# A change to a kernel

A Trainium2 kernel in raw Bass. Each change is traced through the code before it is run; then its result is given, and at the end why.

## The inputs

From the reference program:

~~~python
D_MODEL = 1024
BATCH = 1
SEQ = 512
DEPTH = 1
MEM_LEN = 256
RET_HEADS = 4
RET_HEAD_DIM = 128
RET_WIDTH = RET_HEADS * RET_HEAD_DIM
DIFF_HEADS = 4
DIFF_HALF_DIM = 64
DIFF_V_DIM = 2 * DIFF_HALF_DIM
DIFF_WIDTH = DIFF_HEADS * DIFF_V_DIM
MIX_WIDTH = RET_WIDTH + DIFF_WIDTH
IN_COLS = 4 * RET_WIDTH + 3 * DIFF_WIDTH
MEM_HEADS = 4
MEM_HEAD_DIM = D_MODEL // MEM_HEADS
D_FF = 2816
CHUNK = 128
Q_BLOCK = 128
EPS = 1e-6
NEG_BIG = -1e30
NEG_INF = -1e30
BIG = 1e30
NSA_HEADS = 16
NSA_GROUPS = 4
NSA_HPG = NSA_HEADS // NSA_GROUPS
NSA_DH = 64
NSA_SCALE = NSA_DH ** -0.5
CMP_BLOCK = 32
CMP_STRIDE = 16
CMP_HIDDEN = 128
SEL_BLOCK = 64
SEL_TOPK = 16
N_LOCAL_FORCED = 2
WINDOW = 512
SEL_QBLOCK = 32
WIN_QBLOCK = 128
ML_HEADS = 4
ML_DH = 128
ML_CHUNK = 64
CONV_WIDTH = 4
MEM_DH = 128
MEM_SCALE = MEM_DH ** -0.5
D_FF_2 = -(-8 * D_MODEL // (3 * 256)) * 256
N_BRANCH = 3
NSA_Q = NSA_HEADS * NSA_DH
NSA_KV = NSA_GROUPS * NSA_DH
ML_W = ML_HEADS * ML_DH
def setup_inputs(seed=0):
    out = dict(first_inputs(seed))
    for name, value in second_inputs(seed + 1).items():
        if name != "x":
            out[name + "_2"] = value
    return out
def setup_inputs(seed=0):
    import zlib
    import numpy as np
    out = dict(_drawn_inputs(seed))
    spreads = {}
    factors = {'norm_ffn1': 3.304,
     'ret_norm': 5.545,
     'diff_q_norm': 4.184,
     'diff_k_norm': 4.155,
     'diff_norm': 3.497,
     'norm_mem_q': 8.0,
     'norm_mem_kv': 8.0,
     'mem_q_norm': 8.0,
     'mem_k_norm': 8.0,
     'norm_ffn2': 6.054,
     'cmp_pe_k_2': 64.0,
     'ml_conv_b_2': 28.545,
     'g_mem_2': 5.377,
     'cmp_w1_k_2': 5.018,
     'cmp_w2_k_2': 5.064,
     'cmp_pe_v_2': 8.0,
     'ml_head_g_2': 8.0}
    for name, (base, spread) in spreads.items():
        noise = np.random.default_rng([zlib.crc32(name.encode()), seed]).standard_normal(out[name].shape)
        drawn = base * np.exp(spread * noise) if base else spread * noise
        out[name] = __import__('jax').numpy.asarray(drawn.astype(out[name].dtype))
    for name, factor in factors.items():
        out[name] = (out[name] * factor).astype(out[name].dtype)
    return out
~~~

## The kernel

This version passes the check below. Parts that the changes do not touch are left out, as marked.

~~~python
from contextlib import ExitStack, contextmanager
import numpy as np
import concourse.bass as bass
from concourse import mybir
F32 = mybir.dt.float32
F32R = mybir.dt.float32r
ACT = mybir.ActivationFunctionType
ALU = mybir.AluOpType
AX = mybir.AxisListType
P = 128
D = 1024
T = 512
M = 256
KD = D // P
TT = T // P
MT = M // P
FF = 2816
KF = FF // P
EPS = 1e-6
# ... lines 20 to 25 stand in the diff
RING = 4
DOWN = (8, 8, 6)
G_FFN1, G_MIX, G_MEMQ, G_MEMKV, G_FFN2, G_OUT, G_PRE2, G_MEM2, G_POST2, G_PREF2, G_POSTF2 = range(0, 88, 8)
C_RET, C_DQ, C_DK, C_DN = 88, 89, 90, 91
C_MQ, C_MK = 92, 94
C_LAM = 96
C_HEAD = 100
C_HEADN = 11
C_GATEB = C_HEAD + HEADS * C_HEADN
C_PE = C_GATEB + 8
NPAR = C_PE + CMP_L
K_ID, K_ONE, K_BLK = 0, 128, 256
# ... lines 38 to 56 left out
RET = dict(products=4, splits=4, highs=4, free0=2, free1=1, free2=1, strips=1, scores=4, free4=2, free5=2, outs=1, free7=1,
           stats=2, free3=2, sqs=1, rcp=1, rinv=1, dve=1, cats=1)
LAM = dict(stats=1, free3=1, dve=3)
DIFF = dict(products=3, splits=3, highs=3, free0=1, free1=1, free2=1, strips=1, stats=3, free3=3, sqs=3, rcp=3, rinv=3,
            scores=8, free4=4, free5=4, negmax=8, exps=8, dve=16, probs=4, turned=4, free6=4,
            outs=1, free7=1, cats=1)
MEM1 = dict(products=6, splits=2, highs=2, free0=2, free1=1, free2=1, stats=2, free3=2, sqs=2, rcp=2, rinv=2,
            scores=4, free4=2, free5=2, negmax=4, exps=4, dve=4, probs=4, turned=4, free6=4,
            outs=2, free7=2)
NJ = 32
CMP = dict(products=4, splits=4, highs=4, free0=2, free1=2, dve=2, acts=2, stats=2, free3=2, turned=2, free6=2)
# ... lines 68 to 74 stand in the diff
MEM2 = dict(products=3, splits=1, highs=1, free0=1, free1=1, free2=1, scores=4, free4=2, free5=2, negmax=4, exps=4,
            dve=4, probs=4, turned=4, free6=4, outs=1, free7=1)
MERGE = dict(products=6, splits=3, highs=3, free0=3, free1=3, dve=2)
STREAM = [
    (KF // 2, FFN_UP, [8] * 4), (2, FFN_DOWN, [*DOWN] * 4),
    (HEADS, RET, [8] * 4), (HEADS, DIFF, [8] * 3), (2, OUT_X, [8] * 4),
    (HEADS, MEM1, [8] * 6), (2, OUT_X, [8] * 4),
    (KF // 2, FFN_UP, [8] * 4), (2, FFN_DOWN, [*DOWN] * 4),
    (1, CMP, [8] * 4), (GROUPS, NSA, [8] * 4), (HEADS, ML, [8] * 4), (HEADS, MEM2, [8] * 3),
# ... lines 84 to 95 left out
    def at(self, name, more=0):
        value = self.base.get(name, 0) + more
        if self.turn is not None and self.events.get(name, 0):
            value = self.turn * self.events[name] + value
        return value
    def past(self, events, turns=1):
# ... lines 102 to 106 left out
    def turns(self, engine, turns, events):
        with engine.Fori(0, turns) as i:
            self.turn = i
            self.events = {**events, **{f"loads{s}": k for s, k in slot_loads(events)}}
            yield i
        self.turn, self.events = None, {}
        self.past(events, turns)
def build(nc, xT, memT, mem2T, par, con, tab, headtab, w8, w6, w4, gatew, cmpw1, cmpw2, outT):
    with ExitStack() as ctx:
        def sb(name, *shape):
            return ctx.enter_context(nc.sbuf_tensor(name, [P, *shape], F32))
# ... lines 118 to 121 left out
        bank = [ctx.enter_context(nc.psum_tensor(f"bank{b}", [P, 512], F32)) for b in range(8)]
        x = sb("x", KD, T)
        hhi, hlo = sbr("hhi", KD, T), sbr("hlo", KD, T)
        hid = sb("hid", KF, T)
        big = sb("big", KD * T)
        memh = sb("memh", KD, M)
        slot = [sb(f"slot{s}", KD, P) for s in range(RING)]
        slot += [hid[:, t:t + 2, :].rearrange("p a (b c) -> p (a b) c", c=P) for t in (16, 20)]
        parts = [sbr(f"parts{s}", 2, KD, P) for s in range(2)]
# ... lines 131 to 137 stand in the diff
        rinv = sb("rinv", T)
        silu = sb("silu", 3, T)
        qs = sb("qs", 2, T)
        ks = sb("ks", 2, T)
        vs = sb("vs", T)
        PT = sb("PT", TT, T)
        sc = sb("sc", 2, T)
        ex = sb("ex", 3, T)
        lanes = sb("lanes", 64)
        hp = sb("hp", 16)
        gates = sb("gates", TT, 48)
# ... lines 149 to 151 left out
        acol = sb("acol", HEADS, TT)
# ... lines 153 to 160 left out
        h32 = hid[:, 8:16, :]
        strip = hid[:, 19, :]
        sqh = silu[:, 1:3, :]
        PTc = o_sb[:, 1, :]
        exs = [ex[:, 0, :], ex[:, 1, :], ex[:, 2, :], o_sb[:, 0, :]]
        kvc = hid[:, 8:13, :]
# ... lines 167 to 172 stand in the diff
        ident, ones, blocks64 = consts[:, K_ID:K_ID + P], consts[:, K_ONE:K_ONE + P], consts[:, K_BLK:K_BLK + P]
        negmax, esum = lanes[:, 0:2], lanes[:, 4:8]
        nlam, dn_gain, rsm = lanes[:, 8:9], lanes[:, 9:10], lanes[:, 10:14]
        pebias = lanes[:, 14:16]
# ... lines 177 to 191 left out
        free = [sem(f"bank{b}_free") for b in range(8)]
        products = sem("panel_products")
        stats = sem("sums_over_partitions")
        scores = sem("scores_made")
        turned = sem("probs_turned")
        outs = sem("attention_out")
        gates_made = sem("gates_made")
        rcp = sem("reciprocal_mean_square")
        h32s = sem("h_tiles")
        hlos = sem("h_low_parts")
# ... lines 202 to 205 left out
        cats = sem("head_outputs")
# ... lines 207 to 212 left out
        hhis = sem("h_high_parts")
        exps = sem("exponentials")
        convs = sem("conv_silus")
        acts = sem("scalar_steps")
# ... lines 217 to 220 left out
        heads = sem("head_tables")
# ... lines 222 to 224 left out
        def _(sp):
# ... lines 226 to 229 left out
            for phase, (turns, events, ktiles) in enumerate(STREAM):
# ... lines 231 to 233 left out
                if phase == 0:
                    for j in range(c):
                        sp.dma_start(slot[j][:, 0:8, :], w8[j]).then_inc(loaded[j], 16)
# ... lines 237 to 256 left out
        def _(pool):
            n = Counts()
            for z in (pc[:, :, :], nought):
                last = pool.memset(z, 0.0)
            last.then_inc(zeros_set, 1)
            def clear_sum(stat):
                pool.wait_ge(stats, n.at("stats", stat))
# ... lines 264 to 287 left out
            def split_turns(turns, events, panels, last=None, between=None):
                with n.turns(pool, turns, events) as i:
                    for nth, j in enumerate(panels):
                        split(nth, j, "act" if last is None else last[nth] if nth < 2 else panels[nth - 2] + 1)
                        if nth == 1 and between is not None:
                            between(i)
# ... lines 294 to 333 left out
            pool.wait_ge(free[3], n.at("free3"))
            pool.wait_ge(free[6], n.at("free6"))
            def group_gates(i):
                pool.wait_ge(outs, n.at("outs"))
                pool.wait_ge(probs, n.at("probs"))
                pool.wait_ge(acts, n.at("acts"))
                pool.tensor_copy(kc2[:, :], kc_all.rearrange("p (g b) -> p g b", g=GROUPS)[:, bass.ds(i, 1), :].rearrange("p a b -> p (a b)"))
                pool.tensor_copy(vb[:, :, :].rearrange("p a b -> p (a b)"),
                                 vb_all[:, bass.ds(i, 1), :].rearrange("p a b -> p (a b)"))
# ... lines 343 to 354 stand in the diff
            cleared_before_turns()
            sum_in_turns(2, OUT_Z, 4)
            sum_tiles(1)
# ... lines 358 to 361 left out
        def _(pe):
            n = Counts()
            def panel(j, out, moving, stationary_tokens=False, k0=0, ks_=KD, start=True, stop=True, load=1):
                pe.wait_ge(loaded[j], 16 * n.at(f"loads{j}", load))
# ... lines 366 to 375 left out
            def h_panel(nth, out, stationary_tokens=False, ready=None, between=None):
                high, low = (parts[nth % 2][:, c, :, :] for c in range(2))
                pe.wait_ge(splits, n.at("splits", nth + 1))
                if stationary_tokens:
                    for t in range(TT):
                        tokens = slice(t * P, (t + 1) * P)
                        if t >= 1 and between is not None:
                            between(t)
                        for k in range(KD):
                            pe.matmul(out(t), hhi[:, k, tokens], high[:, k, :], start=(k == 0), stop=False)
                            pe.matmul(out(t), hhi[:, k, tokens], low[:, k, :], start=False, stop=False)
                            mm = pe.matmul(out(t), hlo[:, k, tokens], high[:, k, :], start=False, stop=(k == KD - 1))
                else:
                    for k in range(KD):
                        if ready is not None:
                            pe.wait_ge(hhis, ready - KD + k + 1)
                        pe.matmul(out, high[:, k, :], hhi[:, k, :], start=(k == 0), stop=False)
                        pe.matmul(out, low[:, k, :], hhi[:, k, :], start=False, stop=False)
                    if between is not None:
                        between()
                    for k in range(KD):
                        if ready is not None:
                            pe.wait_ge(hlos, ready - KD + k + 1)
                        mm = pe.matmul(out, high[:, k, :], hlo[:, k, :], start=False, stop=(k == KD - 1))
                mm.then_inc(products, 1)
            def emptied(b, more=0):
                pe.wait_ge(free[b], n.at(f"free{b}", more))
            def stat(k, matrix, *sources):
# ... lines 404 to 408 left out
                mm.then_inc(stats, 1)
# ... lines 410 to 427 left out
            def out_product(events, moving, ready_sem, ready, ktiles=(KD,)):
# ... lines 429 to 477 left out
            def retention_turn(tails):
# ... lines 479 to 496 left out
                mm.then_inc(outs, 1)
# ... lines 498 to 500 left out
            pe.matmul(bank[3][:, 0:2], ones[0:64, :], lprod[0:64, :], start=True, stop=True).then_inc(stats, 1)
# ... lines 502 to 508 left out
            with n.turns(pe, HEADS, DIFF):
# ... lines 510 to 528 left out
                causal_out(bank[7], lambda j: vs[:, j * P:(j + 1) * P]).then_inc(outs, 1)
# ... lines 530 to 535 left out
            with n.turns(pe, HEADS, MEM1):
# ... lines 537 to 561 left out
                for c in range(2):
                    emptied(7, c)
                    for j in range(MT):
                        mm = pe.matmul(bank[7][:, :], vs[:, j * M + c * P:j * M + (c + 1) * P], PT[:, j, :],
                                       start=(j == 0), stop=(j == MT - 1))
                    mm.then_inc(outs, 1)
            out_product(OUT_X, hid, free[7], n.at("free7"))
            norm()
            n.past(NORM)
            ffn(FFN_DOWN, True)
            norm()
# ... lines 573 to 588 stand in the diff
                mm = pe.matmul(bank[3][0:4, t * P:T], lf[:, 1, t, :], tables[:, K_CUM:K_CUM + T - t * P],
                               start=(t == 0), stop=(t == TT - 1))
            mm.then_inc(stats, 1)
            emptied(6)
            for t in range(TT):
                pe.matmul(bank[6][0:4, t * P:T], lf[:, 2, t, :], tables[:, K_CUM:K_CUM + T - t * P],
                          start=(t == 0), stop=False)
            for t in range(TT):
# ... lines 597 to 602 stand in the diff
                mm = pe.matmul(bank[3][:, 4 * t:4 * t + 4], rows[0:4, 0, t * P:(t + 1) * P], ident[0:4, 0:4],
# ... lines 604 to 612 stand in the diff
            width = (GROUPS + 1) * CMP_N
            for row, b, done in ((slice(0, 64), 3, stats), (slice(64, P), 6, turned)):
                emptied(b)
                for l in range(CMP_L):
                    mm = pe.matmul(bank[b][:, 0:width].rearrange("p (g b) -> p g b", b=CMP_N), w1c[row, l, :],
                                   kvc[row, :, l:l + CMP_S * (CMP_N - 1) + 1:CMP_S],
# ... lines 619 to 621 left out
            pe.matmul(bank[3][:, 0:GROUPS * CMP_N], w2[:, 0:P], hidk, start=True, stop=True).then_inc(stats, 1)
# ... lines 623 to 626 left out
            mm.then_inc(turned, 1)
# ... lines 628 to 636 left out
            def turn_compressed(i):
                pe.wait_ge(probs, n.at("probs", i + 1))
                emptied(6, i)
                pe.transpose(bank[6][:, 0:P], pc[:, :, :].rearrange("p a b -> p (a b)"), ident).then_inc(turned, 1)
            def first_compressed():
                emptied(0, 1)
                emptied(1, 1)
                pe.wait_ge(heads, n.at("heads", 1))
# ... lines 645 to 649 left out
            with n.turns(pe, GROUPS, NSA):
# ... lines 651 to 660 left out
                for s in range(NJ + 4):
# ... lines 662 to 672 left out
                    if s >= 4 and (s - 4) % 4 == 3:
# ... lines 674 to 682 left out
                        if head % 2 == 1 and br == 1:
                            mm.then_inc(outs, 1)
# ... lines 685 to 687 left out
            pe.wait_ge(acts, n.at("acts"))
            for s in range(8):
                scores_of(s, [ident[0:4, s % 4:s % 4 + 1].to_broadcast([4, P])],
# ... lines 691 to 693 left out
                pe.wait_ge(sqs, n.at("sqs"))
                stat(-1, ones, sqh[:, 0, :])
            def mlstm_turn(tails):
                emptied(0)
# ... lines 698 to 707 stand in the diff
                emptied(6)
                for j in range(TT + 1):
                    if j < TT:
                        scores_of(j, [ks[:, 0, j * P:(j + 1) * P]], [qs[:, 0, j * P:T]], T - j * P)
                    if j >= 1:
                        a = j - 1
                        emptied(4 + a % 2, a // 2 + 1)
                        mm = pe.matmul(bank[7][:, a * P:T], vs[:, a * P:j * P], PT[:, a, a * P:T],
                                       start=(a == 0), stop=(j == TT))
                        if j == TT:
                            mm.then_inc(outs, 1)
                        mm = pe.matmul(bank[6][:, a * P:T], ones, PT[:, a, a * P:T],
                                       start=(a == 0), stop=(j == TT))
                mm.then_inc(turned, 1)
            turns_with_tails(HEADS, ML, mlstm_turn, (normed_sum,))
            pe.wait_ge(mems, n.at("mems"))
            with n.turns(pe, HEADS, MEM2):
# ... lines 725 to 743 left out
                mm.then_inc(outs, 1)
            branches_done = (n.at("cats"), n.at("free7"))
            with n.turns(pe, KD, MERGE):
                for j, (k0, kt) in enumerate(((0, 8), (8, 4), (12, 4))):
# ... lines 748 to 750 left out
                    pe.wait_ge(cats, branches_done[0])
# ... lines 752 to 762 left out
        def _(act):
            n = Counts()
            act.dma_start(params[:, :], par).then_inc(params_loaded, 16)
# ... lines 766 to 769 left out
            act.dma_start(gate_w[:, :, :], gatew).then_inc(cmp_loaded, 16)
# ... lines 771 to 779 left out
            def head_square(k, half, source, read):
                act.wait_ge(stats, n.at("stats", read))
                act.activation(sqh[:, half, 0:source.shape[1]], source, ACT.Square).then_inc(sqs, 1)
            def copy(out, source, b, scale=1.0):
                act.activation(out, source, ACT.Copy, scale=scale).then_inc(free[b], 1)
# ... lines 785 to 796 left out
            def high_part(nth, j, product, load=1):
                act.wait_ge(loaded[j], 16 * n.at(f"loads{j}", load))
                if product is not None:
                    act.wait_ge(products, n.at("products", product))
                act.activation(parts[nth % 2][:, 0, :, :], slot[j][:, 0:KD, :], ACT.Copy).then_inc(highs, 1)
# ... lines 802 to 839 left out
            def place_turned(k, i, blocks):
                act.wait_ge(turned, n.at("turned", k + 1))
# ... lines 842 to 850 left out
            def load_strip(i):
                act.wait_ge(cats, n.at("cats"))
                act.dma_start(strip[:, :], headtab[bass.ds(i, 1)].rearrange("a p t -> p (a t)")).then_inc(strips, 16)
            with n.turns(act, HEADS, RET) as i:
# ... lines 855 to 860 left out
                act.wait_ge(cats, n.at("cats"))
                act.activation(silu[:, 0, :], bank[0][:, :], ACT.Silu).then_inc(free[0], 1)
                act.wait_ge(outs, n.at("outs", 1))
                copy(o_sb[:, 0, :], bank[7][:, :], 7)
                act.wait_ge(free[3], n.at("free3", 1))
                head_square(0, 0, o_sb[:, 1, :], 1)
                root(0)
            act.wait_ge(stats, n.at("stats", 1))
            act.activation(le, bank[3][:, 0:2], ACT.Exp).then_inc(free[3], 1)
            n.past(LAM)
            with n.turns(act, HEADS, DIFF) as i:
# ... lines 872 to 885 left out
                act.wait_ge(outs, n.at("outs", 1))
# ... lines 887 to 891 left out
            with n.turns(act, HEADS, MEM1) as i:
                act.wait_ge(products, n.at("products", 2))
                act.wait_ge(stats, n.at("stats"))
                act.activation(sqh[:, 0, :], bank[0][:, :], ACT.Square).then_inc(sqs, 1)
                root(0)
                for c in range(2):
                    act.wait_ge(products, n.at("products", c + 3))
                    act.wait_ge(stats, n.at("stats", 1))
# ... lines 900 to 909 left out
                for c in range(2):
                    act.wait_ge(outs, n.at("outs", c + 1))
# ... lines 912 to 917 left out
            root(0)
            for k in range(KD):
                act.wait_ge(xs, n.at("xs", k + 1))
# ... lines 921 to 928 stand in the diff
            act.wait_ge(acts, 2)
# ... lines 930 to 941 stand in the diff
            act.wait_ge(acts, n.at("acts", 1))
            act.activation(hidk, bank[3][:, 0:all_n], ACT.Silu, bias=pebias[:, 0:1]).then_inc(free[3], 1)
            act.wait_ge(turned, n.at("turned", 1))
            act.activation(pebias[:, 1:2], bank[6][:, bias_at:bias_at + 1], ACT.Copy).then_inc(acts, 1)
            act.wait_ge(acts, n.at("acts", 2))
            act.wait_ge(dves, n.at("dve", 2))
            for a in range(4):
                mm = act.activation(hidv[:, :, a, 0:CMP_N], bank[6][:, 0:all_n].rearrange("p (g b) -> p g b", g=GROUPS),
                                    ACT.Silu, bias=pebias[:, 1:2])
            mm.then_inc(free[6], 1)
            act.wait_ge(stats, n.at("stats", 2))
# ... lines 953 to 955 left out
            with n.turns(act, GROUPS, NSA) as i:
# ... lines 957 to 965 left out
                def place_compressed(s):
                    act.wait_ge(turned, n.at("turned", s + 1))
# ... lines 968 to 972 left out
                act.wait_ge(free[3], n.at("free3", 1))
# ... lines 974 to 980 left out
                for s in range(NJ + 3):
# ... lines 982 to 991 left out
                    if s >= 4 and (s - 4) % 16 == 15:
                        pair = (s - 4) // 16
                        act.wait_ge(outs, n.at("outs", pair + 1))
                        copy(hid[:, bass.ds(i * 2 + pair, 1), :].rearrange("p a t -> p (a t)"), bank[7][:, :], 7)
                act.wait_ge(outs, n.at("outs", 2))
                copy(hid[:, bass.ds(i * 2 + 1, 1), :].rearrange("p a t -> p (a t)"), bank[7][:, :], 7)
            for s in range(8):
                act.wait_ge(scores, n.at("scores", s + 1))
                copy((negM if s < 4 else emb)[:, s % 4, :], bank[4 + s % 2][:, :], 4 + s % 2,
                     -1.0 if s < 4 else 1.0)
# ... lines 1002 to 1008 stand in the diff
                for c, dst in ((0, qs), (1, ks)):
# ... lines 1010 to 1019 stand in the diff
                act.wait_ge(turned, n.at("turned", 1))
                act.activation(var[:, :], bank[6][:, :], ACT.Abs).then_inc(free[6], 1)
                act.wait_ge(free[7], n.at("free7", 1))
                head_square(0, 0, o_sb[:, 0, :], 0)
                root(0)
            with n.turns(act, HEADS, MEM2) as i:
                act.wait_ge(products, n.at("products", 1))
                copy(qs[:, 0, :], bank[0][:, :], 0, P ** -0.5)
                act.wait_ge(products, n.at("products", 2))
                copy(ks[:, 0, 0:M], bank[1][:, 0:M], 1)
                act.wait_ge(products, n.at("products", 3))
                copy(vs[:, 0:MT * P], bank[2][:, 0:MT * P], 2)
                for s in range(TT + 2):
                    if s < TT:
                        exponential(s, M)
                    if s >= 2:
# ... lines 1036 to 1050 stand in the diff
            for k in range(KD):
                act.wait_ge(xs, n.at("xs", k + 1))
                square(k, k % 2, x[:, k, :])
            n.past(ADD_Z)
# ... lines 1055 to 1061 left out
        def _(dve):
            n = Counts()
            def reciprocal_mean(k, r, scale, eps, width=T):
                dve.wait_ge(stats, n.at("stats", k + 1))
                dve.tensor_scalar(var[:, 0:width], bank[3][:, 0:width], scale, eps, ALU.mult, ALU.add).then_inc(free[3], 1)
                dve.wait_ge(free[3], n.at("free3", k + 1))
# ... lines 1068 to 1071 left out
            def apply_norm(g):
                for k in range(KD + 2):
                    if k < KD:
                        scaled(h32[:, k, :], x[:, k, :], params[:, g + k:g + k + 1]).then_inc(h32s, 1)
                    if k >= 2:
                        a = k - 2
                        dve.wait_ge(hhis, n.at("hhis", a + 1))
                        dve.tensor_tensor(hlo[:, a, :], h32[:, a, :], hhi[:, a, :].bitcast(F32),
                                          ALU.subtract).then_inc(hlos, 1)
# ... lines 1081 to 1086 left out
            def ffn_up():
                with n.turns(dve, KF // 2, FFN_UP) as i:
                    for u in range(2):
                        dve.wait_ge(free[0], n.at("free0", u + 1))
                        dve.wait_ge(products, n.at("products", 2 * u + 2))
                        dve.tensor_tensor(tile(hid, i * 2 + u), silu[:, u, :], bank[1][:, :],
                                          ALU.mult).then_inc(free[1], 1)
            def norm_memory(g):
                reciprocal_mean(0, 0, 1.0 / D, EPS, M)
                for k in range(KD):
                    last = scaled(memh[:, k, :], memh[:, k, :], params[:, g + k:g + k + 1], M)
                last.then_inc(mems, 1)
                n.past(MEM_NORM)
            def ffn_down():
                n.past(CLEAR)
                with n.turns(dve, 2, FFN_DOWN) as i:
                    for u in range(4):
                        dve.wait_ge(products, n.at("products", len(DOWN) * (u + 1)))
                        dve.scalar_tensor_tensor(tile(x, i * 4 + u), bank[u % 2][:, :], 0.5, tile(x, i * 4 + u),
                                                 ALU.mult, ALU.add).then_inc(xs, 1)
# ... lines 1107 to 1113 left out
            def masked_scores(k, width, mask, b_more=0, s_more=0):
# ... lines 1115 to 1120 left out
                dve.tensor_scalar(negmax[:, k % 2:k % 2 + 1], maxs[:, k % 2:k % 2 + 1], -1.0, None,
                                  ALU.mult).then_inc(negmaxs, 1)
            def normalise(k, width, gate=None, d_more=0, e_more=0, buffers=(ex[:, 0, :], ex[:, 1, :], ex[:, 2, :])):
# ... lines 1124 to 1129 left out
                if gate is None:
                    dve.tensor_scalar(e, e, r, None, ALU.mult).then_inc(probs, 1)
# ... lines 1132 to 1145 left out
            with n.turns(dve, HEADS, RET) as i:
# ... lines 1147 to 1149 left out
                for j in range(TT):
                    b = 4 + j % 2
                    dve.wait_ge(scores, n.at("scores", j + 1))
                    dve.tensor_tensor(PT[:, j, j * P:T], bank[b][:, 0:T - j * P], strip[:, 0:T - j * P],
                                      ALU.mult).then_inc(free[b], 1)
                dve.wait_ge(stats, n.at("stats", 1))
                dve.wait_ge(free[7], n.at("free7", 1))
                dve.scalar_tensor_tensor(o_sb[:, 1, :], bank[3][:, :], -1.0 / P, o_sb[:, 0, :],
                                         ALU.mult, ALU.add).then_inc(free[3], 1)
                reciprocal_mean(1, 0, 1.0 / P, EPS)
                scaled(o_sb[:, 1, :], o_sb[:, 1, :], params[:, C_RET:C_RET + 1]).then_inc(dves, 1)
                dve.wait_ge(dves, n.at("dve", 1))
                dve.wait_ge(free[0], n.at("free0", 2))
                dve.tensor_tensor(tile(hid, i), o_sb[:, 1, :], silu[:, 0, :], ALU.mult).then_inc(cats, 1)
            dve.tensor_tensor(lprod[0:64, :], params[0:64, C_LAM:C_LAM + 2], params[0:64, C_LAM + 2:C_LAM + 4],
                              ALU.mult).then_inc(dves, 1)
            dve.tensor_scalar(dn_gain, params[:, C_DN:C_DN + 1], 1.0 - LAM_INIT, None, ALU.mult).then_inc(dves, 1)
            dve.wait_ge(free[3], n.at("free3", 1))
# ... lines 1168 to 1170 left out
            with n.turns(dve, HEADS, DIFF) as i:
                reciprocal_mean(0, 0, 1.0, 64 * EPS)
                scaled(qs[:, 0, :], bank[0][:, :], params[:, C_DQ:C_DQ + 1]).then_inc(free[0], 1)
                reciprocal_mean(1, 1, 1.0 / 64, EPS)
                scaled(ks[:, 0, :], bank[1][:, :], params[:, C_DK:C_DK + 1]).then_inc(free[1], 1)
                dve.wait_ge(strips, 16 * n.at("strips", 1))
                for s in range(8 + 1):
# ... lines 1178 to 1180 left out
                    if s >= 1:
# ... lines 1182 to 1187 left out
                        if m == 0:
                            dve.tensor_scalar(e, e, r, None, ALU.mult).then_inc(dves, 1)
                        else:
                            dve.tensor_scalar(r, r, nlam, None, ALU.mult).then_inc(dves, 1)
                            dve.wait_ge(dves, n.at("dve", 2 * a + 2))
                            dve.scalar_tensor_tensor(o_sb[:, row % 2, 0:width], e, r, ex[:, (a - 1) % 3, 0:width],
                                                     ALU.mult, ALU.add).then_inc(probs, 1)
                reciprocal_mean(2, 2, 1.0 / P, EPS)
                scaled(tile(hid, i + HEADS), bank[7][:, :], dn_gain).then_inc(free[7], 1)
                dve.wait_ge(free[7], n.at("free7", 1))
                dve.tensor_copy(lanes[:, 40:41], lanes[:, 8:9]).then_inc(cats, 1)
            out_x()
            norm(G_MEMQ)
            with n.turns(dve, HEADS, MEM1):
                reciprocal_mean(0, 0, 1.0 / M, EPS, M)
                for c in range(2):
                    last = scaled(ks[:, c, 0:M], bank[0][:, c * M:(c + 1) * M], params[:, C_MK + c:C_MK + c + 1], M)
                last.then_inc(free[0], 1)
                reciprocal_mean(1, 1, 1.0, M * EPS)
                for c in range(2):
                    scaled(qs[:, c, :], bank[1 + c][:, :], params[:, C_MQ + c:C_MQ + c + 1]).then_inc(free[1 + c], 1)
# ... lines 1209 to 1219 left out
            reciprocal_mean(0, 0, 1.0 / D, EPS)
            for k in range(KD):
                scaled(x[:, k, :], x[:, k, :], params[:, G_OUT + k:G_OUT + k + 1]).then_inc(xs, 1)
# ... lines 1223 to 1229 stand in the diff
            dve.wait_ge(free[2], n.at("free2", 1))
            dve.tensor_scalar(lf[:, 0, :, :], ifp[:, :, 4:8], 0.0, None, ALU.min).then_inc(dves, 1)
            dve.wait_ge(dves, n.at("dve", 1))
            dve.wait_ge(acts, 4)
            dve.tensor_tensor(lf[:, 1, :, :], lf[:, 0, :, :], lf[:, 3, :, :], ALU.subtract).then_inc(dves, 1)
            dve.tensor_tensor(lf[:, 2, :, :], lf[:, 3, :, :], lf[:, 0, :, :], ALU.subtract).then_inc(dves, 1)
            dve.wait_ge(turned, n.at("turned", 1))
            dve.tensor_copy(rows[0:4, 0, :], bank[6][0:4, :]).then_inc(free[6], 1)
            dve.wait_ge(free[6], n.at("free6", 1))
# ... lines 1239 to 1241 left out
            dve.wait_ge(stats, n.at("stats", 1))
            dve.tensor_tensor(rows[0:4, 2, :], bank[3][0:4, :], rows[0:4, 1, :], ALU.add).then_inc(free[3], 1)
            dve.wait_ge(stats, n.at("stats", 2))
            dve.tensor_copy(acol[:, :, :], bank[3][:, 0:16].rearrange("p (t h) -> p h t", t=TT)).then_inc(free[3], 1)
            n.past(GATES)
            dve.wait_ge(gates_made, 1)
            dve.tensor_copy(kvc[:, GROUPS, 0:CMP_L], params[:, C_PE:C_PE + CMP_L]).then_inc(dves, 1)
# ... lines 1249 to 1251 left out
            dve.wait_ge(turned, n.at("turned", 2))
            for a in range(4):
                rows_a, at = slice(32 * a, 32 * a + 32), a // 2 * P + 64 * (a % 2)
                last = dve.tensor_copy(vb_all[rows_a, :, at:at + 64],
                                       bank[6][rows_a, 0:GROUPS * 64].rearrange("p (g b) -> p g b", g=GROUPS))
            last.then_inc(free[6], 1)
            n.past(CMP)
            with n.turns(dve, GROUPS, NSA):
                dve.wait_ge(heads, n.at("heads", 1))
# ... lines 1261 to 1278 left out
                def back(s):
# ... lines 1280 to 1289 left out
                    if s >= 1:
                        dve.wait_ge(turned, n.at("turned", s))
                    dve.tensor_tensor(pc[:, :, 0:CMP_N], e4, cgate.unsqueeze(2).to_broadcast([P, 4, CMP_N]),
                                      ALU.mult).then_inc(probs, 1)
# ... lines 1294 to 1305 left out
                        head, br, row = a // 8, a // 4 % 2, a % 4
                        normalise(a, (row + 1) * P, ggate[:, row, head * 3 + 1 + br:head * 3 + 2 + br], 20, 4, exs)
            n.past(SPREAD)
# ... lines 1309 to 1314 stand in the diff
                    y = o_sb[:, c, :]
                    for tap in range(4):
                        w = hp[:, 4 * c + tap:4 * c + tap + 1]
                        if tap == 0:
                            dve.tensor_scalar(y, xp[:, c, 0:T], w, None, ALU.mult).then_inc(dves, 1)
                        else:
                            dve.wait_ge(dves, n.at("dve", 4 * c + tap))
                            dve.scalar_tensor_tensor(y, xp[:, c, tap:tap + T], w, y, ALU.mult, ALU.add).then_inc(dves, 1)
# ... lines 1323 to 1327 left out
                for j in range(TT):
# ... lines 1329 to 1331 left out
                    dve.scalar_tensor_tensor(PT[:, j, j * P:T], bank[b][:, 0:w], P ** -0.5, hid[:, 18 + j, 0:w],
                                             ALU.mult, ALU.mult).then_inc(free[b], 1)
                dve.wait_ge(free[6], n.at("free6", 1))
# ... lines 1335 to 1338 left out
                dve.wait_ge(outs, n.at("outs", 1))
                dve.tensor_tensor(o_sb[:, 0, :], bank[7][:, :], var[:, :], ALU.mult).then_inc(free[7], 1)
                reciprocal_mean(0, 0, 1.0 / P, EPS)
                scaled(o_sb[:, 1, :], o_sb[:, 0, :], hp[:, 10:11]).then_inc(dves, 1)
                dve.wait_ge(dves, n.at("dve", 15))
                dve.wait_ge(free[0], n.at("free0", 2))
                dve.tensor_tensor(tile(hid, i + 8), o_sb[:, 1, :], silu[:, 0, :], ALU.mult).then_inc(cats, 1)
# ... lines 1346 to 1351 left out
            with n.turns(dve, KD, MERGE) as i:
                for j in range(3):
                    dve.wait_ge(free[0], n.at("free0", j + 1))
                    dve.wait_ge(products, n.at("products", 2 * j + 2))
                    dve.tensor_tensor(ex[:, j, :], silu[:, j, :], bank[1][:, :], ALU.mult).then_inc(free[1], 1)
                    if j == 1:
                        dve.wait_ge(free[1], n.at("free1", 2))
                        dve.tensor_tensor(sc[:, 0, :], ex[:, 0, :], ex[:, 1, :], ALU.add).then_inc(dves, 1)
                dve.wait_ge(free[1], n.at("free1", 3))
                dve.wait_ge(dves, n.at("dve", 1))
                dve.tensor_tensor(tile(big8, i), sc[:, 0, :], ex[:, 2, :], ALU.add).then_inc(dves, 1)
            def add_z(z, g, events):
                reciprocal_mean(0, 0, 1.0 / D, EPS)
                for k in range(KD + 1):
                    if k < KD:
                        scaled(z[:, k, :], z[:, k, :], params[:, g + k:g + k + 1]).then_inc(dves, 1)
# ... lines 1368 to 1380 left out
def _panels(np_, w, cols, k0=0, k1=None):
    w = w[k0:k1]
    a = w.reshape(w.shape[0] // P, P, w.shape[1])
    return [np_.ascontiguousarray(a[:, :, c].transpose(1, 0, 2)) for c in cols]
# ... lines 1385 to 1400 left out
    for hd in range(HEADS):
# ... lines 1402 to 1408 left out
def kernel(**inputs):
# ... lines 1410 to 1413 left out
    I = {k: _np.asarray(v) for k, v in inputs.items()}
    def W(name):
        return I[name][0]
    def cols(start, width=P):
        return slice(start, start + width)
    def two(a, b, width=64):
        return _np.r_[a:a + width, b:b + width]
    w8, w6, w4 = [], [], []
# ... lines 1422 to 1431 left out
    win = W("w_in")
    for hd in range(HEADS):
        w8.extend(_panels(_np, win, [cols(b * 512 + hd * P) for b in range(4)]))
    for hd in range(HEADS):
        w8.extend(_panels(_np, win, [cols(2048 + b * 512 + hd * P) for b in range(3)]))
    w8.extend(_panels(_np, W("w_out"), [cols(m * P) for m in range(KD)]))
    for hd in range(HEADS):
# ... lines 1439 to 1443 left out
    win = W("w_in_2")
# ... lines 1445 to 1447 left out
    w8.extend(_panels(_np, win, [two(kv(0, g), kv(1, g)) for g in range(GROUPS)]))
    for g in range(GROUPS):
        w8.extend(_panels(_np, win, [cols(g * 256), cols(g * 256 + P), two(kv(2, g), kv(4, g)),
                                     two(kv(3, g), kv(5, g))]))
    ml0 = 1024 + 1536 + 48
    if0 = ml0 + 1536
    o0 = if0 + 8
# ... lines 1455 to 1462 stand in the diff
        w8.extend(_panels(_np, mkv, [cols(hd * P), cols(512 + hd * P)]))
    for m in range(KD):
        w8.extend(_panels(_np, win, [cols(gm0 + m * P)]))
        w8.extend(_panels(_np, W("w_proj_nsa_2"), [cols(m * P)]))
        w8.extend(_panels(_np, win, [cols(gm0 + D + m * P)]))
        w4.extend(_panels(_np, W("w_proj_ml_2"), [cols(m * P)]))
        w8.extend(_panels(_np, win, [cols(gm0 + 2 * D + m * P)]))
        w4.extend(_panels(_np, W("w_proj_mem_2"), [cols(m * P)]))
# ... lines 1471 to 1483 left out
    for hd in range(HEADS):
# ... lines 1485 to 1504 left out
~~~

## The check

Each version is built for the chip and then run in the instruction-level simulator with its race detector on. The run must end, and the outputs must be finite and agree with the reference within bounds. A version can fail by a data race, a semaphore race, a deadlock, NaN or inf, wrong values, a read of memory that it has not written, or a refusal by the build. The simulator fills memory that was never written with NaN and refuses most reads of bytes that still belong to an earlier tile.

## Change 1, to the kernel above

~~~diff
--- before.py
+++ after.py
@@ -20,6 +20,7 @@
 NEG = -1e30
 HEADS = 4
 CMP_L, CMP_S, CMP_N = 32, 16, 31
+GATE_COLS = 56
 GROUPS = 4
 LAM_INIT = 0.2
 SLOTS = 6
@@ -68,7 +69,7 @@
 NSA = dict(products=4, splits=4, highs=4, free0=1, free1=1, free2=1, free3=1, heads=1, twins=1,
            scores=8 + NJ, free4=4 + NJ // 2, free5=4 + NJ // 2, cmps=4, negmax=NJ, exps=4 + NJ,
            dve=20 + NJ, probs=4 + NJ, turned=4 + NJ, free6=4 + NJ, outs=2, free7=2)
-GATES = dict(gates=1, acts=5, free2=1, dve=4, stats=2, free3=2, turned=1, free6=1)
+GATES = dict(outs=1, free7=1, gates=1, acts=5, free2=1, dve=4, stats=2, free3=2, turned=1, free6=1)
 SPREAD = dict(scores=8, free4=4, free5=4)
 ML = dict(products=4, splits=4, highs=4, free0=2, free1=1, free2=1, heads=1, dve=15, convs=2, exps=4, scores=4, free4=2,
           free5=2, outs=1, turned=1, free6=1, free7=1, sqs=1, stats=1, free3=1, rcp=1, rinv=1, cats=1)
@@ -131,7 +132,7 @@
         params = sb("params", NPAR)
         consts = sb("consts", K_BASE)
         tables = sb("tables", NTAB)
-        gate_w = sb("gate_w", KD, 56)
+        gate_w = sb("gate_w", KD, GATE_COLS)
         w2 = sb("w2", P + 64)
         ssum = sb("ssum", T)
         var = sb("var", T)
@@ -167,6 +168,7 @@
         kc_all = hid[:, 15, 0:GROUPS * CMP_N]
         hidk = hid[:, 13, 0:GROUPS * CMP_N]
         hidv = hid[:, 14, :].rearrange("p (g a b) -> p g a b", g=GROUPS, a=4)
+        gate_rows = hid[0:GATE_COLS, 17, :]
         vb_all = hid[:, 16:18, :].rearrange("p a (b c) -> p (a b) c", c=2 * P)
         rows = hid[:, 18:22, :]
         negM, emb = big8[:, 0:HEADS, :], big8[:, HEADS:2 * HEADS, :]
@@ -343,12 +345,7 @@
                 pool.tensor_copy(ggate[:, :, :], gates[:, :, bass.ds(i * 12, 12)]).then_inc(heads, 1)
             split_turns(GROUPS, NSA, range(4), (-1, 0), group_gates)
             n.past(SPREAD)
-            def head_params(i):
-                pool.wait_ge(cats, n.at("cats"))
-                pool.tensor_copy(hp[:, 12:16], acol[:, bass.ds(i, 1), :].rearrange("p a t -> p (a t)"))
-                pool.tensor_copy(hp[:, 0:C_HEADN],
-                                 params[:, bass.ds(C_HEAD + i * C_HEADN, C_HEADN)]).then_inc(heads, 1)
-            split_turns(HEADS, ML, range(4), (0, 0), head_params)
+            split_turns(HEADS, ML, range(4), (0, 0))
             with n.turns(pool, HEADS, MEM2):
                 split(0, 0, -1)
             split_turns(KD, MERGE, (0, 2, 4))
@@ -573,16 +570,25 @@
             n.past(RESCALE)
             norm()
             n.past(NORM)
+            def group_product(g):
+                emptied(g % 2, g // 2)
+                h_panel(g, bank[g % 2][:, :], ready=None if g else n.at("hlos"))
             pe.wait_ge(tables_loaded, 16)
             pe.wait_ge(params_loaded, 16)
             pe.wait_ge(cmp_loaded, 48)
             pe.wait_ge(h32s, n.at("h32s"))
+            emptied(7)
+            for k in range(KD):
+                mm = pe.matmul(bank[7][0:GATE_COLS, :], gate_w[:, k, :], h32[:, k, :], start=(k == 0), stop=(k == KD - 1))
+            mm.then_inc(outs, 1)
+            group_product(0)
+            emptied(7, 1)
             emptied(2)
             for t in range(TT):
-                for k in range(KD):
-                    mm = pe.matmul(bank[2][:, t * 56:(t + 1) * 56], h32[:, k, t * P:(t + 1) * P], gate_w[:, k, :],
-                                   start=(k == 0), stop=(k == KD - 1))
+                mm = pe.matmul(bank[2][:, t * GATE_COLS:(t + 1) * GATE_COLS], gate_rows[:, t * P:(t + 1) * P],
+                               ident[0:GATE_COLS, 0:GATE_COLS], start=True, stop=True)
             mm.then_inc(gates_made, 1)
+            group_product(1)
             pe.wait_ge(dves, n.at("dve", 3))
             emptied(3)
             for t in range(TT):
@@ -597,6 +603,7 @@
                 mm = pe.matmul(bank[6][0:4, t * P:(t + 1) * P], ifp[:, t, 0:4], ident, start=False,
                                stop=(t == TT - 1))
             mm.then_inc(turned, 1)
+            group_product(2)
             emptied(6, 1)
             emptied(3, 1)
             for t in range(TT):
@@ -604,9 +611,7 @@
                                start=True, stop=True)
             mm.then_inc(stats, 1)
             n.past(GATES)
-            for g in range(GROUPS):
-                emptied(g % 2, g // 2)
-                h_panel(g, bank[g % 2][:, :])
+            group_product(3)
             emptied(0, 2)
             emptied(1, 2)
             pe.wait_ge(dves, n.at("dve", 1))
@@ -698,10 +703,10 @@
                 h_panel(0, bank[0][:, :])
                 emptied(1)
                 h_panel(1, bank[1][:, :], between=tails[0])
+                emptied(2)
+                h_panel(2, lambda t: bank[2][:, t * P:(t + 1) * P], True)
                 emptied(0, 1)
-                h_panel(2, bank[0][:, :])
-                emptied(2)
-                h_panel(3, lambda t: bank[2][:, t * P:(t + 1) * P], True)
+                h_panel(3, bank[0][:, :])
                 pe.wait_ge(convs, n.at("convs", 2))
                 emptied(2, 1)
                 emptied(7)
@@ -921,8 +926,10 @@
                 square(k, k % 2, x[:, k, :])
             n.past(RESCALE)
             norm()
+            act.wait_ge(outs, n.at("outs", 1))
+            copy(gate_rows, bank[7][0:GATE_COLS, :], 7)
             act.wait_ge(gates_made, 1)
-            g4 = bank[2][:, 0:TT * 56].rearrange("p (t c) -> p t c", t=TT)
+            g4 = bank[2][:, 0:TT * GATE_COLS].rearrange("p (t c) -> p t c", t=TT)
             act.activation(gates[:, :, :], g4[:, :, 0:48], ACT.Sigmoid).then_inc(acts, 1)
             act.wait_ge(free[2], n.at("free2", 1))
             act.activation(lf[:, 3, :, :], ifp[:, :, 4:8], ACT.Abs).then_inc(acts, 1)
@@ -930,12 +937,16 @@
             act.activation(lf[:, 3, :, :], lf[:, 3, :, :], ACT.Exp, scale=-1.0).then_inc(acts, 1)
             act.wait_ge(acts, 3)
             act.activation(lf[:, 3, :, :], lf[:, 3, :, :], ACT.Ln, bias=1.0).then_inc(acts, 1)
+            def place_group(g):
+                act.wait_ge(products, n.at("products", g + 1))
+                copy(kvc[:, g, :], bank[g % 2][:, :], g % 2)
+            for g in (0, 1):
+                place_group(g)
             act.wait_ge(free[3], n.at("free3", 1))
             act.activation(rows[0:4, 3, :], rows[0:4, 2, :], ACT.Exp, scale=-1.0).then_inc(acts, 1)
             n.past(GATES)
-            for g in range(GROUPS):
-                act.wait_ge(products, n.at("products", g + 1))
-                copy(kvc[:, g, :], bank[g % 2][:, :], g % 2)
+            for g in (2, 3):
+                place_group(g)
             all_n, bias_at = GROUPS * CMP_N, GROUPS * CMP_N
             act.wait_ge(stats, n.at("stats", 1))
             act.activation(pebias[:, 0:1], bank[3][:, bias_at:bias_at + 1], ACT.Copy).then_inc(acts, 1)
@@ -1002,7 +1013,6 @@
             n.past(SPREAD)
             act.wait_ge(pads, 1)
             with n.turns(act, HEADS, ML):
-                act.wait_ge(heads, n.at("heads", 1))
                 for c in range(2):
                     act.wait_ge(products, n.at("products", c + 1))
                     copy(xp[:, c, 3:T + 3], bank[c][:, :], c)
@@ -1010,10 +1020,10 @@
                     act.wait_ge(dves, n.at("dve", 4 * c + 4))
                     act.activation(dst[:, 0, :], o_sb[:, c, :], ACT.Silu, bias=hp[:, 8 + c:9 + c]).then_inc(convs, 1)
                 act.wait_ge(products, n.at("products", 3))
+                copy(vs[:, :], bank[2][:, :], 2)
+                act.wait_ge(products, n.at("products", 4))
                 act.wait_ge(cats, n.at("cats"))
                 act.activation(silu[:, 0, :], bank[0][:, :], ACT.Sigmoid).then_inc(free[0], 1)
-                act.wait_ge(products, n.at("products", 4))
-                copy(vs[:, :], bank[2][:, :], 2)
                 for j in range(TT):
                     act.wait_ge(dves, n.at("dve", 9 + j))
                     act.activation(hid[:, 18 + j, 0:T - j * P], hid[:, 18 + j, 0:T - j * P], ACT.Exp).then_inc(exps, 1)
@@ -1036,15 +1046,18 @@
                         place_turned(s - 2, s - 2, MT)
                 act.wait_ge(outs, n.at("outs", 1))
                 copy(hid[:, bass.ds(i + 12, 1), :].rearrange("p a t -> p (a t)"), bank[7][:, :], 7)
-            with n.turns(act, KD, MERGE):
-                high_part(0, 0, -1)
-                high_part(1, 2, -3)
-                for j in range(3):
-                    if j == 1:
-                        high_part(2, 4, 1)
-                    act.wait_ge(products, n.at("products", 2 * j + 1))
-                    act.wait_ge(free[1], n.at("free1", j) if j < 1 else n.at("free1", j - 1))
-                    act.activation(silu[:, j, :], bank[0][:, :], ACT.Sigmoid).then_inc(free[0], 1)
+            high_part(0, 0, -1)
+            for last in (False, True):
+                with n.turns(act, 1 if last else KD - 1, MERGE):
+                    high_part(1, 2, -3)
+                    for j in range(3):
+                        if j == 1:
+                            high_part(2, 4, 1)
+                        if j == 2 and not last:
+                            high_part(0, 0, 5, load=2)
+                        act.wait_ge(products, n.at("products", 2 * j + 1))
+                        act.wait_ge(free[1], n.at("free1", j) if j < 1 else n.at("free1", j - 1))
+                        act.activation(silu[:, j, :], bank[0][:, :], ACT.Sigmoid).then_inc(free[0], 1)
             n.past(CLEAR)
             z_squares(2, OUT_Z, 4, hid, 1)
             root(0)
@@ -1223,7 +1236,7 @@
             n.past(RESCALE)
             norm(G_PRE2)
             dve.wait_ge(acts, 1)
-            g4 = bank[2][:, 0:TT * 56].rearrange("p (t c) -> p t c", t=TT)
+            g4 = bank[2][:, 0:TT * GATE_COLS].rearrange("p (t c) -> p t c", t=TT)
             dve.tensor_tensor(ifp[:, :, :], g4[:, :, 48:56],
                               params[:, C_GATEB:C_GATEB + 8].unsqueeze(1).to_broadcast([P, TT, 8]),
                               ALU.add).then_inc(free[2], 1)
@@ -1309,6 +1322,10 @@
             dve.wait_ge(turned, n.at("turned"))
             dve.memset(xp[:, :, 0:3], 0.0).then_inc(pads, 1)
             with n.turns(dve, HEADS, ML) as i:
+                dve.tensor_scalar(hp[:, 12:16], acol[:, bass.ds(i, 1), :].rearrange("p a t -> p (a t)"), 1.0, None,
+                                  ALU.mult)
+                dve.tensor_scalar(hp[:, 0:C_HEADN], params[:, bass.ds(C_HEAD + i * C_HEADN, C_HEADN)], 1.0, None,
+                                  ALU.mult).then_inc(heads, 1)
                 dve.wait_ge(heads, n.at("heads", 1))
                 for c in range(2):
                     dve.wait_ge(free[c], n.at(f"free{c}", 1))
@@ -1455,8 +1472,8 @@
     mq0 = o0 + 512
     gm0 = mq0 + 512
     for hd in range(HEADS):
-        w8.extend(_panels(_np, win, [cols(ml0 + hd * P), cols(ml0 + 512 + hd * P), cols(o0 + hd * P),
-                                     cols(ml0 + 1024 + hd * P)]))
+        w8.extend(_panels(_np, win, [cols(ml0 + hd * P), cols(ml0 + 512 + hd * P), cols(ml0 + 1024 + hd * P),
+                                     cols(o0 + hd * P)]))
     mkv = W("w_mem_kv_2")
     for hd in range(HEADS):
         w8.extend(_panels(_np, win, [cols(mq0 + hd * P)]))
~~~

### Trace

1. Hunks in order.
 - `GATE_COLS = 56` is new.
 - `GATES` gains `outs=1, free7=1`.
 - `gate_w` keeps its size under the new name.
 - `gate_rows = hid[0:56, 17, :]` is a new alias.
 - Pool loses `head_params`, with its `cats` wait, its two `hp` copies and its `heads` increment.
 - PE gates: 8 matmuls into bank 7, then 4 identity matmuls into bank 2. The group products (banks 0/1) are interleaved.
 - PE ML: panel 2 goes to bank 2 and panel 3 to bank 0.
 - ACT: bank 7 is copied to `gate_rows`; `place_group` writes `kvc`; the ML `heads` wait goes; the `vs` copy moves earlier; MERGE hoists `high_part(0, ...)`.
 - DVE: the `g4` width is renamed, and two `tensor_scalar` ops write `hp`.
 - Host: ML panels 2 and 3 are swapped.

2. Gate shapes. The first product has lhsT `gate_w[:, k, :]` [128,56] and rhs `h32[:, k, :]` [128,512]. Its output is 56 partitions by 512 fp32, 2048 bytes, exactly one bank. The second has lhsT `gate_rows[:, t*P:(t+1)*P]` [56,128] and rhs `ident[0:56,0:56]`, giving [128,56] at column 56t, ending at 224. That is the old token-major layout, so `g4` reads the same columns. Each `start=True` clears bits over the bank, not data, as the Trainium skill's PSUM page says. Every one of these groups is a single matmul, so nothing is lost.

3. Who writes `gate_rows` before PE reads it? ACT runs `act.wait_ge(outs, n.at("outs", 1))`, then `copy(gate_rows, bank[7][0:GATE_COLS, :], 7)`, which raises `free[7]` by 1. PE reads after `emptied(7, 1)`, base+1. All 56 partitions and 512 columns are written. ScalarE reading PSUM and writing SBUF is legal.

4. Does hid tile 17 belong to someone else? Slot 4 is hid 16:18. The stream gives FFN and CMP four panels or the DOWN pattern, and `rows` (hid 18:22) already overlaps slot 5 in this phase, so slots 4 and 5 are idle. FFN-down reads of hid are PE reads before the `outs` matmul. `vb_all` is written by DVE after `gates_made`, later than the PE reads.

5. Counts. `outs` and `free7` each rise once in GATES, and the event table carries both. PE, ACT and DVE visibly call `n.past(GATES)`. Pool's call stands in left-out lines, but pool's later absolute waits on `free3` and `free6` need that table too.

6. `kvc` is hid 8:13 and `h32` is hid 8:16. Can `place_group(0)` overwrite a live `h32[:,0]`? It waits for products base+1. Group 0 runs `h_panel` with `ready = n.at("hlos")`; for k=0 it waits hlos base-7 and for k=7 base. Each `hlos` increment is on the DVE subtraction that reads `h32[:, a]`, and that waited on `hhis`. The gate matmuls precede group 0 on PE, and matmuls complete in order. All `h32` readers are therefore done. The same number is used for `hhis`: in `apply_norm` one hhi and one hlo go together per tile, so the totals agree. DVE's write of `kvc[:, GROUPS]` (hid 12) waits for `gates_made`.

7. Do `ifp` or `lf` share tiles 8 or 9, now overwritten earlier? Their definitions are left out; no printed line puts them there.

8. Deadlock in GATES? PE order is gates, group 0, `emptied(7,1)`, turn into bank 2, group 1, dve 3, stats 1, turned, group 2, stats 2, group 3.
 - ACT does the copy, gates_made, acts 1 to 4, place 0, place 1, then waits `free3` 1.
 - DVE needs acts 4 for its second and third steps; acts 4 needs only gates_made and `free2`.
 - Places 0 and 1 need products 1 and 2, both before PE's wait on dve 3.
 - Group 2 needs `emptied(0,1)`, met by place 0 before ACT's `free3` wait.
 - Group 3 needs `emptied(1,1)`, met by place 1.
 - `free3` 1 follows stats 1 and turned, both earlier than group 2.
 - Final `emptied(0,2)` and `emptied(1,2)` follow places 2 and 3.

 No cycle. Groups also need pool's `splits`. ACT shows no `high_part` here, so pool makes both parts; whether pool waits on a gate step first is in left-out lines.

9. `acts` values: the new copies raise `free` semaphores only, so the absolute waits 1, 2, 3 and 4 keep their meaning. Exp on `rows` stays the fifth.

10. `hp` on DVE. Turn i writes columns 12:16, then 0:11 with `.then_inc(heads, 1)`, then `dve.wait_ge(heads, n.at("heads", 1))`. The Trainium skill's VectorE page says its drain does not make a same-engine read-after-write safe; the wait supplies that fence. The first write has no increment of its own, but it precedes the second in the strict FIFO and the wait is on the later one.
 - WAR with ACT's `bias=hp[:, 8 + c:9 + c]`: ACT increments `convs`, PE waits `convs` 2 before scores, and DVE waits those scores in the same turn. Ordered before turn i+1.
 - WAR with DVE's `hp[:, 10:11]`: that op raised dve 15 and was waited.
 - ACT's removed `heads` wait: it reads `hp` only after dve 4c+4, and those tap ops follow the heads wait on DVE.
 - `acol` was written by DVE with a `free3` increment and later `free3` waits on DVE pass it.

11. Could `heads` increments from two engines meet a wrong wait? Pool's fourth NSA increment was waited by DVE in NSA. PE's NSA waits precede the `turned` that DVE awaits before ML. They are ordered.

12. Does pool need the lost `cats` wait for its splits? It writes only `parts`, guarded by `last` (0, 0): all earlier turns' products are complete. Later panels wait on product nth-1.

13. ML swap. Host panels are q, k, v, o. PE sends 2 to bank 2 by token (v) and 3 to bank 0 (o) after `emptied(0, 1)`. ACT copies `vs` at products 3 and applies Sigmoid to bank 0 at products 4. The `vs` copy now precedes the `cats` wait. Are the old `vs` reads finished? In the previous turn ACT waited `turned` 1, raised by a PE matmul after the last `vs` matmul. In turn 0, ACT passed NSA `outs` 2 and the SPREAD scores. `silu[:, 0]` still waits `cats`, whose tail runs in `h_panel(1)`, earlier than panel 3, so no cycle.

14. MERGE on ACT. Prologue: loads0 base+1 and products base-1, equal to the old turn-0 values. Turn t issues panel 2, panel 4, then for t=0..6 the next panel 0 with `high_part(0, 0, 5, load=2)`. Products 6t+5 is the h product of panel 4, the last user of `parts[0]`, which implies pool's split was done. Loads0 is base+t+2, the next turn's fill; the refill of slot 0 waits for product 6t+4, which does not need the pending Sigmoid. The `highs` sequence stays 3t+1, 3t+2, 3t+3. The last turn, base advanced by 7, issues two, totalling 1+7*3+2=24=8*3. The `free1` waits are unchanged.

15. Weighing. No printed line gives a fault. The riskiest new access is ACT's early write of `kvc` over `h32`, closed by `ready=None if g else n.at("hlos")` ahead of products base+1. What remains is hidden pool order and the hidden placement of `lf` and `ifp`. The forecast is a pass.

Verdict before the run: it passes the check (chance of passing: 83 in 100).

### Result

The version passed the check.

## Why change 1 passed

A near version failed with a data race:

~~~text
RaceCondition: Single-core race (core 0)
READ(hhi) without proper synchronization with prior op WRITE(hhi) which is Activation instruction #424, but this READ is only synchronized with Activation instructions through #423.
Prior Instruction I-6464 : ACT Activation wait:S[h_tiles]>=38 out=[dt.float32r@hhi_set+2560:[[4096, 128], [1, 512]]] in=[dt.float32@hid_set+6656:[[11264, 128], [1, 512]], 0, 1, 0] func=ActivationFunctionType.Copy  update:S[h_high_parts]++1
[cut]
~~~

From that version to this one:

~~~diff
--- before.py
+++ after.py
@@ -573,5 +573,5 @@
             def group_product(g):
                 emptied(g % 2, g // 2)
-                h_panel(g, bank[g % 2][:, :])
+                h_panel(g, bank[g % 2][:, :], ready=None if g else n.at("hlos"))
             pe.wait_ge(tables_loaded, 16)
             pe.wait_ge(params_loaded, 16)
~~~

The weakest place is the move of the first group product ahead of the waits that used to cover it. In the kernel before, all four `h_panel` calls came after `pe.wait_ge(dves, n.at("dve", 3))`. DVE raises that only after `apply_norm`, which waits on every `hhis` and writes every `hlo` tile. Now `group_product(0)` runs behind `pe.wait_ge(h32s, n.at("h32s"))`, which proves that `h32` is written, but not that ACT has made all of `hhi` from it: DVE raises the last `h32s` after its wait for the fifth `hhis`, so tiles 0 to 4 are covered and tiles 5 to 7 are not.

`ready=None if g else n.at("hlos")` restores the order. `n.past(NORM)` has run, so with KD = 8 the waits on `hhis` and then `hlos` run from base-7 to base. Groups 1 to 3 follow on PE and inherit them.

The near version lacked only that argument. Its message names the ACT copy to `hhi` at element 2560, tile 5, from `hid` at 6656, tile 13, which is `h32[:, 5, :]`. The reading instruction is not printed; it is likely a matmul of group 0.

The `hlos` waits also put DVE's reads of `h32` before product 1, after which `place_group(0)` overwrites hid tile 8. The rule comes from the message and the code: a read must be ordered after the write of its own bytes.

On a chip. No chip run of this version is shown, and a pass in the simulator leaves that open.

The trace in hindsight. The forecast was right. Step 6 decided it: it computed the waits for both semaphores, but argued them for the overwrite of `h32` by `kvc` and never stated the read of `hhi` before ACT's write, which is the race the near run reports. Step 10's close for `acol` does not hold as given: no DVE `free3` wait lies between that write and the first ML turn. The printed order goes through PE's `emptied(3)` in CMP and then `turned`. Steps 7 and 8 leaned on hidden lines for `ifp`, `lf` and pool's splits, and step 5 for pool's `n.past(GATES)`; the pass settles those doubts for the simulator. The 24 `highs` of step 14 recount correctly.

To carry over. When a matmul block is moved ahead of a wait on a later stage, check that each operand is still covered by a wait, its own or an earlier one on that engine: here a wait for the fp32 tiles did not cover all of the high and low parts that other engines derive from them.
